# Retention and convolution layer with product-key expert feed-forward and final normalisation

A Trainium2 kernel in raw Bass, and a series of changes to it. Each change is traced through the code, then its result is given.

The kernel first projects all 1056 tokens block by block and writes the results to DRAM scratch. It then treats eight tiles of 128 prompt tokens and one tile of 32 sample tokens. For each tile a `mixer` generator computes retention, the output projection and the expert choice, and `experts` gathers expert rows into an eight-slot `ring`, takes dot products on the vector engine, applies GELU on the scalar engine and accumulates into `expert_sum` on the tensor engine. While tile t is in `experts`, the mixer of tile t + 1 is advanced slot by slot on the same engines. Explicit semaphores order the engines, among them `dotted`, `slot_free` and `diag_ready` inside a tile, and `y_ready` and `y_out` around the output buffer `y_sb`.

## The inputs

The reference program's inputs, by name, type and shape:

~~~text
x_prompt: float32 [1, 1024, 1024]
x_sample: float32 [1, 32, 1024]
state_ret: float32 [1, 1, 4, 128, 128]
state_conv: float32 [1, 1, 2, 512]
norm_mix_g: float32 [1, 1024]
w_in: float32 [1, 1024, 3584]
conv_w: float32 [1, 3, 512]
w_out: float32 [1, 1024, 1024]
norm_ffn_g: float32 [1, 1024]
peer_wq: float32 [1, 1024, 2048]
peer_keys1: float32 [1, 8, 128, 128]
peer_keys2: float32 [1, 8, 128, 128]
peer_u: float32 [1, 16384, 1024]
peer_v: float32 [1, 16384, 1024]
norm_final_g: float32 [1024]
~~~

## The kernel

This version passes the check below. Parts that the changes do not touch are left out, as marked.

~~~python
from contextlib import ExitStack
import concourse.bass as bass
from concourse import mybir
F32 = mybir.dt.float32
I32 = mybir.dt.int32
U32 = mybir.dt.uint32
ALU = mybir.AluOpType
ACT = mybir.ActivationFunctionType
AX_X = mybir.AxisListType.X
P = 128
D = 1024
KC = D // P
SEQ = 1024
DEC = 32
TOK = SEQ + DEC
TILES = SEQ // P
H = 4
RET = H * P
CH = (D - RET) // P
PH = 8
BLK = 2 * PH
NK = 128
TOPK = 16
STEPS = PH * TOPK
QUADS = P // DEC
SAMPLE_STEPS = STEPS // QUADS
RING = 8
PAIR = 2
SLOTS = STEPS // PAIR
WQ_RES = 4
WQ_BUF = 2
EPS = 1e-6
LOWEST = -3.0e38
S_ROPE, S_KDECAY, S_QKT, S_SCORES, S_DECAYED, S_OUT, S_GATED, S_GATEDT = 2, 4, 5, 6, 7, 8, 9, 12
S_WOUT = 13
S_X1, S_XN, S_XNT = 21, 22, 23
S_QUERY = 25
S_TOP = 31
S_PAIRS = 47
S_BEST = 48
S_PICK = 56
def layer_kernel(nc, xT, x, w_ret, w_conv, w_out, wq, keysT, uv, g_mix, g_ffn, g_fin, conv_w, conv_state,
                 ret_state, cos_sin, decay_p, decay_s, edge_p, edge_s, block_decay, ident, sel, iota,
                 y, out_ret_p, out_ret_s, out_conv_p, out_conv_s):
    proj = nc.dram_tensor("proj_scratch", (TOK, 4 * RET), F32).ap()
    convT = nc.dram_tensor("conv_scratch", (CH * P, TOK), F32).ap()
    with ExitStack() as ctx:
        def sb(name, shape, dt=F32):
            return ctx.enter_context(nc.sbuf_tensor(name, shape, dt))
        def sem(name):
            return ctx.enter_context(nc.semaphore(name))
# ... lines 52 to 76 left out
        best_i = sb("best_i", [P, PH, TOPK], U32)
        half_i = sb("half_i", [P, 2, STEPS], U32)
        half_f = sb("half_f", [P, 2, STEPS])
        pick_f = sb("pick_f", [P, 2, STEPS])
        idx_next = sb("idx_next", [P, STEPS], I32)
        idx_cur = sb("idx_cur", [P, STEPS], I32)
        gate_next = sb("gate_next", [P, PH, TOPK])
        gate_cur = sb("gate_cur", [P, STEPS])
        dots = sb("dots", [P, STEPS])
        acts = sb("acts", [P, STEPS])
        weights = sb("weights", [P, STEPS])
        reduced = sb("reduced", [P, 2 * PH])
        stat = sb("stat", [P, 8])
# ... lines 90 to 122 left out
        expert_sum = ctx.enter_context(nc.psum_tensor("expert_sum", [P, D], F32))
        x1_ps = ctx.enter_context(nc.psum_tensor("x1_ps", [P, D], F32))
        tp = ctx.enter_context(nc.psum_tensor("tp", [P, 2, 512], F32))
        mm = ctx.enter_context(nc.psum_tensor("mm", [P, 2, 512], F32))
# ... lines 127 to 130 left out
        g_mix_in = sem("g_mix_in")
        wblk_in = [sem("wblk_in0"), sem("wblk_in1")]
        squared = sem("squared")
        summed = sem("summed")
        rooted = sem("rooted")
        normed = sem("normed")
        p1_ready = sem("p1_ready")
        p1_taken = sem("p1_taken")
        p1_copied = sem("p1_copied")
        c_ready = sem("c_ready")
        stored_out = [sem(f"stored_out{i}") for i in range(3)]
        conv_out_done = sem("conv_out_done")
        p1_dve = sem("p1_dve")
        tails_out = sem("tails_out")
        tile_in = sem("tile_in")
        silu_done = sem("silu_done")
        rotated = sem("rotated")
        qkT_ready = sem("qkT_ready")
        qkT_copied = sem("qkT_copied")
        scores_ready = sem("scores_ready")
        decayed_ready = sem("decayed_ready")
        ret_ready = sem("ret_ready")
        ret_squared = sem("ret_squared")
        ret_rooted = sem("ret_rooted")
        gated = sem("gated")
        gatedT_ready = sem("gatedT_ready")
        gatedT_copied = sem("gatedT_copied")
        wout_ready = sem("wout_ready")
        x1_ready = sem("x1_ready")
        x1_squared = sem("x1_squared")
        xn_ready = sem("xn_ready")
        xnT_ready = sem("xnT_ready")
        xnT_copied = sem("xnT_copied")
        wq_res_in = sem("wq_res_in")
        wq_in = [sem(f"wq_in{i}") for i in range(WQ_BUF)]
        query_blk = sem("query_blk")
        query_copied = sem("query_copied")
        keyed = sem("keyed")
        keyed_copied = sem("keyed_copied")
        exp_in = sem("exp_in")
        exp_done = sem("exp_done")
        chosen = sem("chosen")
        mix_dve = sem("mix_dve")
        state_out = sem("state_out")
        landed = [sem(f"landed{i}") for i in range(RING)]
        slot_free = sem("slot_free")
        idx_copied = sem("idx_copied")
        xn_copied = sem("xn_copied")
        gate_copied = sem("gate_copied")
        dotted = sem("dotted")
        gelu_done = sem("gelu_done")
        weighed = sem("weighed")
        diag_ready = sem("diag_ready")
        sum_started = sem("sum_started")
        sum_squared = sem("sum_squared")
        sum_stat = sem("sum_stat")
        y_ready = sem("y_ready")
        y_out = sem("y_out")
        MIX_OPS = 148
        P1_OPS = 3 + 9 * CH
        CHUNKS = [(0, 512), (512, 1024), (1024, TOK)]
        STREAMED = BLK - WQ_RES
        CONSTS = [
            (g_ffn_sb[:, :], g_ffn), (g_fin_sb[:, :], g_fin),
            (conv_w_sb[:, :, :], conv_w), (ident_sb[:, :], ident), (sel_sb[:, :], sel), (iota_sb[:, :], iota),
            (decay_p_sb[:, :, :], decay_p), (decay_s_sb[:, :, :], decay_s), (edge_p_sb[:, :, :], edge_p),
            (edge_s_sb[:, :, :], edge_s), (conv_tail[:, 1], conv_state),
            (keys_sb[:, :, :], keysT), (w_out_sb[:, :, :], w_out),
        ]
        pool_waited, dve_waited = sem("pool_waited"), sem("dve_waited")
        def wait(eng, s, value):
            if not isinstance(value, int) or value > 0:
                eng.wait_ge(s, value)
        def wait_apart(eng, s, value):
            if not isinstance(value, int) or value > 0:
                eng.wait_ge(s, value)
                eng.sem_inc(pool_waited if eng is nc.gpsimd else dve_waited, 1)
        def advance(program, slot):
            while program is not None and program[1] <= slot:
                program[1] = next(program[0], SLOTS + 1)
        def started(generator):
            return [generator, -1]
        def bc(ap, axis, n):
            ap = ap.unsqueeze(axis)
            shape = list(ap.shape)
            shape[axis] = n
            return ap.broadcast_to(shape)
        block = ctx.enter_context(nc.Block())
        @block.sync
        def _(sp):
            sp.sem_inc(y_out, 16)
            for k in range(KC):
                sp.dma_start(xnT_all[:, k, :], xT[k * P:(k + 1) * P, :]).then_inc(xT_in, 16)
            sp.dma_start(g_mix_sb[:, :], g_mix).then_inc(g_mix_in, 16)
            for b in range(4 + CH):
                if b >= 2:
                    sp.wait_ge(p1_ready, (TILES + 1) * (b - 1))
                if b < 4:
                    sp.dma_start(w_blk[:, b % 2, :, :], w_ret[b]).then_inc(wblk_in[b % 2], 16)
                else:
                    sp.dma_start(w_blk[:, b % 2, :, 0:3 * P], w_conv[b - 4]).then_inc(wblk_in[b % 2], 16)
                if b == 1:
                    for dst, src in CONSTS:
                        sp.dma_start(dst, src).then_inc(consts_in, 16)
                    for i in range(WQ_RES):
                        sp.dma_start(wq_sb[:, i, :, :], wq[i]).then_inc(wq_res_in, 16)
            sp.wait_ge(p1_dve, P1_OPS)
            sp.dma_start(out_conv_p, conv_tail[:, 0]).then_inc(tails_out, 16)
            sp.dma_start(out_conv_s, conv_tail[:, 1]).then_inc(tails_out, 16)
            sp.wait_ge(tails_out, 32)
            for s in stored_out:
                sp.wait_ge(s, 16 * 12)
            sp.wait_ge(conv_out_done, 16 * CH)
            sp.wait_ge(p1_ready, (TILES + 1) * (4 + CH))
            def load_tile(t, n):
                if n == P:
                    rows = bass.ds(t * P, P)
                else:
                    rows = bass.ds(SEQ, n)
                wait(sp, chosen, t)
                wait(sp, sum_started, t)
                sp.dma_start(qkvg[0:n, :], proj[rows, :]).then_inc(tile_in, 16)
                sp.dma_start(cs_sb[0:n, :, :], cos_sin[rows, :, :]).then_inc(tile_in, 16)
                sp.dma_start(x1_next[0:n, :], x[rows, :]).then_inc(tile_in, 16)
                sp.dma_start(catT[:, H:, 0:n],
                             convT[:, rows].rearrange("(c p) t -> p c t", p=P)).then_inc(tile_in, 16)
                for i in range(STREAMED):
                    before = t * BLK + WQ_RES + i - WQ_BUF + 1
                    if i < WQ_BUF:
                        before = t * BLK
                    wait(sp, query_blk, before)
                    sp.dma_start(wq_sb[:, WQ_RES + i % WQ_BUF, :, :], wq[WQ_RES + i]).then_inc(wq_in[i % WQ_BUF], 16)
            def store_tile(t, n):
                sp.wait_ge(y_ready, t + 2)
                rows = bass.ds(t * P, P) if n == P else bass.ds(SEQ, n)
                sp.dma_start(y[rows, :], y_sb[0:n, :]).then_inc(y_out, 16)
            load_tile(0, P)
            with sp.Fori(0, TILES - 1) as t:
                load_tile(t + 1, P)
                store_tile(t, P)
            sp.wait_ge(chosen, TILES)
            sp.dma_start(out_ret_p, state[:, :, :]).then_inc(state_out, 16)
            sp.wait_ge(state_out, 16)
            sp.dma_start(state[:, :, :], ret_state).then_inc(state_out, 16)
            load_tile(TILES, DEC)
            sp.wait_ge(chosen, TILES + 1)
            sp.dma_start(out_ret_s, state[:, :, :]).then_inc(state_out, 16)
            store_tile(TILES - 1, P)
            store_tile(TILES, DEC)
            sp.wait_ge(state_out, 48)
            sp.wait_ge(y_out, 16 * (TILES + 2))
        @block.gpsimd
        def _(pool):
            def gathers(base, ks):
                for k in ks:
                    wait_apart(pool, slot_free, base + k + 1)
                    pool.indirect_dma_start(ring[:, k % RING, :], None, uv,
                                            bass.IndirectOffsetOnAxis(ap=idx_cur[:, k:k + 1], axis=0)
                                            ).then_inc(landed[k % RING], 16)
            def take(t, i):
                half = slice(i * STEPS // 2, (i + 1) * STEPS // 2)
                pool.tensor_copy(idx_cur[:, half], idx_next[:, half]).then_inc(idx_copied, 1)
                wait_apart(pool, idx_copied, 2 * t + i + 1)
            def tile(t):
                wait_apart(pool, chosen, t + 1)
                take(t, 0)
                gathers(t * STEPS, range(0, 2 * RING))
                take(t, 1)
                gathers(t * STEPS, range(2 * RING, STEPS))
            with pool.Fori(0, TILES) as t:
                tile(t)
            pool.wait_ge(idx_copied, 2 * TILES + QUADS)
            gathers(TILES * STEPS, range(SAMPLE_STEPS))
        @block.scalar
        def _(act):
            for k in range(KC):
                act.wait_ge(xT_in, 16 * KC)
                if k >= 2:
                    act.wait_ge(summed, k - 1)
                act.activation(squares[:, k % 2, :], xnT_all[:, k, :], ACT.Square).then_inc(squared, 1)
            act.wait_ge(summed, KC)
            act.wait_ge(eps_set, 1)
            for i, (lo, hi) in enumerate(CHUNKS):
                src = [x1_ps[:, 0:512], x1_ps[:, 512:1024], tp[:, 1, 0:DEC]][i]
                act.activation(rstd_all[:, lo:hi], src, ACT.Sqrt, bias=eps_sb[:, :], scale=1.0 / D).then_inc(rooted, 1)
            for n in range(4 * (TILES + 1)):
                b, t = divmod(n, TILES + 1)
                m = P if t < TILES else DEC
                act.wait_ge(p1_ready, n + 1)
                if n >= 3:
                    act.wait_ge(stored_out[n % 3], 16 * (n // 3))
                act.activation(stored[0:m, n % 3, :], p1[n % 3][0:m, :], ACT.Copy).then_inc(p1_copied, 1)
                act.wait_ge(p1_copied, n + 1)
                act.dma_start(proj[t * P:t * P + m, b * RET:(b + 1) * RET],
                              stored[0:m, n % 3, :]).then_inc(stored_out[n % 3], 16)
            for c in range(CH):
                if c >= 1:
                    act.wait_ge(p1_taken, 6 * c - 3)
                for i, (lo, hi) in enumerate(CHUNKS):
                    n = 4 * (TILES + 1) + 9 * c + i
                    act.wait_ge(p1_ready, n + 1)
                    act.activation(gate_c[:, lo:hi], p1[n % 3][:, 0:hi - lo], ACT.Copy).then_inc(c_ready, 1)
# ... lines 333 to 337 left out
            def mixer(t, n):
# ... lines 339 to 343 left out
                    act.wait_ge(qkT_ready, t * 2 + i + 1)
                    act.activation(qkT[:, i * H:(i + 1) * H, 0:n],
                                   tp[:, i, :].rearrange("p (h c) -> p h c", h=H)[:, :, 0:n],
                                   ACT.Copy).then_inc(qkT_copied, 1)
                yield S_GATED + 1
                act.wait_ge(ret_squared, t + 1)
                act.activation(stat[0:n, 0:H], stat[0:n, 0:H], ACT.Sqrt, bias=eps_sb[0:n, :],
                               scale=1.0 / P).then_inc(ret_rooted, 1)
                yield S_GATEDT
                act.wait_ge(gatedT_ready, t + 1)
                act.activation(catT[:, 0:H, 0:n], mm[:, 0, :].rearrange("p (h c) -> p h c", h=H)[:, :, 0:n],
                               ACT.Copy).then_inc(gatedT_copied, 1)
                yield S_X1
                act.wait_ge(x1_ready, t + 1)
                wait(act, xn_copied, t)
                act.activation(xn_next[0:n, :], x1_next[0:n, :], ACT.Square,
                               accum_out=stat[0:n, 4:5]).then_inc(x1_squared, 1)
                act.wait_ge(x1_squared, 2 * t + 1)
                act.activation(stat[0:n, 4:5], stat[0:n, 4:5], ACT.Sqrt, bias=eps_sb[0:n, :],
                               scale=1.0 / D).then_inc(x1_squared, 1)
                yield S_XNT
                for i in range(2):
                    if i:
                        yield S_XNT + 1
                    act.wait_ge(xnT_ready, t * 2 + i + 1)
                    act.activation(xnT[:, i * 4:(i + 1) * 4, 0:n],
                                   tp[:, i, :].rearrange("p (h c) -> p h c", h=4)[:, :, 0:n],
                                   ACT.Copy).then_inc(xnT_copied, 1)
                for g in range(4):
                    yield S_QUERY + 4 * g + 3
                    act.wait_ge(query_blk, t * BLK + 4 * g + 4)
                    if g >= 2:
                        act.wait_ge(keyed, t * 4 + g - 1)
                    act.activation(qT[:, g % 2, :, 0:n],
                                   mm[:, g % 2, :].rearrange("p (b c) -> p b c", b=4)[:, :, 0:n],
                                   ACT.Copy).then_inc(query_copied, 1)
                    yield S_QUERY + 4 * g + 5
                    act.wait_ge(keyed, t * 4 + g + 1)
                    act.activation(scores[0:n, 4 * g:4 * g + 4, :],
                                   tp[0:n, g % 2, :].rearrange("p (b c) -> p b c", b=4),
                                   ACT.Copy).then_inc(keyed_copied, 1)
                yield S_PICK + 1
                act.wait_ge(exp_in, t + 1)
                act.activation(gate_next[0:n], gate_next[0:n], ACT.Exp).then_inc(exp_done, 1)
            def experts(t, steps, n, program):
                act.wait_ge(xn_ready, t + 1)
                if n == P:
                    act.activation(xn_cur[:, :], xn_next[:, :], ACT.Copy).then_inc(xn_copied, 1)
                else:
                    for q in range(QUADS):
                        act.activation(xn_cur[q * DEC:(q + 1) * DEC, :], xn_next[0:DEC, :],
                                       ACT.Copy).then_inc(xn_copied, 1)
                for s in range(steps // PAIR):
                    k = s * PAIR
                    act.wait_ge(dotted, t * STEPS + k + PAIR)
                    act.activation(acts[:, k:k + PAIR], dots[:, k:k + PAIR],
                                   ACT.Gelu_apprx_tanh).then_inc(gelu_done, 1)
                    advance(program, s)
                act.wait_ge(slot_free, RING + t * STEPS + steps)
                act.wait_ge(y_out, 16 * t + 16)
                act.activation(y_sb[0:n, :], expert_sum[0:n, :], ACT.Square,
                               accum_out=stat[0:n, 6:7]).then_inc(sum_squared, 1)
                act.wait_ge(sum_squared, 2 * t + 1)
                act.activation(stat[0:n, 6:7], stat[0:n, 6:7], ACT.Sqrt, bias=eps_sb[0:n, :],
                               scale=1.0 / D).then_inc(sum_squared, 1)
            advance(started(mixer(0, P)), SLOTS)
            with act.Fori(0, TILES - 1) as t:
                experts(t, STEPS, P, started(mixer(t + 1, P)))
            experts(TILES - 1, STEPS, P, started(mixer(TILES, DEC)))
            experts(TILES, SAMPLE_STEPS, DEC, None)
        @block.tensor
        def _(pe):
            pe.wait_ge(normed, 1)
            for k in range(KC):
                pe.wait_ge(squared, k + 1)
                for i, (lo, hi) in enumerate(CHUNKS):
                    dst = [x1_ps[:, 0:512], x1_ps[:, 512:1024], tp[:, 1, 0:DEC]][i]
                    m = pe.matmul(dst, ones, squares[:, k % 2, lo:hi], start=(k == 0), stop=(k == KC - 1))
                m.then_inc(summed, 1)
            n = 0
            for b in range(4):
                pe.wait_ge(wblk_in[b % 2], 16 * (b // 2 + 1))
                for t in range(TILES + 1):
                    m = P if t < TILES else DEC
                    pe.wait_ge(normed, 1 + KC)
                    if n >= 3:
                        pe.wait_ge(p1_copied, n - 2)
                    for k in range(KC):
                        ins = pe.matmul(p1[n % 3][0:m, :], xnT_all[:, k, t * P:t * P + m], w_blk[:, b % 2, k, :],
                                        start=(k == 0), stop=(k == KC - 1))
                    ins.then_inc(p1_ready, 1)
                    n += 1
            taken = 0
            for c in range(CH):
                pe.wait_ge(wblk_in[c % 2], 16 * ((4 + c) // 2 + 1))
                for part in range(3):
                    for lo, hi in CHUNKS:
                        j = taken - 3
                        if j < 0:
                            pe.wait_ge(p1_copied, n + j + 1)
                        elif j % 9 < 3:
                            pe.wait_ge(c_ready, 3 * (j // 9) + j % 9 + 1)
                        else:
                            pe.wait_ge(p1_taken, 6 * (j // 9) + j % 9 - 2)
                        for k in range(KC):
                            ins = pe.matmul(p1[(n + taken) % 3][:, 0:hi - lo],
# ... lines 450 to 456 left out
            pe.wait_ge(p1_dve, P1_OPS)
            pe.sem_inc(slot_free, RING)
            pe.wait_ge(consts_in, 16 * len(CONSTS))
            pe.wait_ge(wq_res_in, 16 * WQ_RES)
# ... lines 461 to 486 left out
                for k in range(KC):
                    yield S_WOUT + k
                    pe.wait_ge(gatedT_copied, t + 1)
                    for j in range(2):
                        ins = pe.matmul(x1_ps[0:n, j * 512:(j + 1) * 512], catT[:, k, 0:n],
                                        w_out_sb[:, k, j * 512:(j + 1) * 512], start=(k == 0), stop=(k == KC - 1))
                ins.then_inc(wout_ready, 1)
                yield S_XNT
                pe.wait_ge(xn_ready, t + 1)
                for i in range(2):
                    if i:
                        yield S_XNT + 1
                    for j in range(4):
                        k = 4 * i + j
                        ins = pe.transpose(tp[:, i, j * P:j * P + n], xn_next[0:n, k * P:(k + 1) * P],
                                           ident_sb[0:n, 0:n])
                    ins.then_inc(xnT_ready, 1)
                for b in range(BLK + 1):
                    yield S_QUERY + b
                    g, j = divmod(b, 4)
                    if j == 0 and g > 0:
                        pe.wait_ge(query_copied, t * 4 + g)
                        if g >= 3:
                            pe.wait_ge(keyed_copied, t * 4 + g - 2)
                        for i in range(4):
                            ins = pe.matmul(tp[0:n, (g - 1) % 2, i * NK:(i + 1) * NK], qT[:, (g - 1) % 2, i, 0:n],
                                            keys_sb[:, 4 * (g - 1) + i, :], start=True, stop=True)
                        ins.then_inc(keyed, 1)
                    if b == BLK:
                        break
                    if b == 0:
                        pe.wait_ge(xnT_copied, t * 2 + 2)
                    if j == 0 and g >= 2:
                        pe.wait_ge(query_copied, t * 4 + g - 1)
                    if b < WQ_RES:
                        w = wq_sb[:, b, :, :]
                    else:
                        i = b - WQ_RES
                        pe.wait_ge(wq_in[i % WQ_BUF], t * 16 * (STREAMED // WQ_BUF) + 16 * (i // WQ_BUF + 1))
                        w = wq_sb[:, WQ_RES + i % WQ_BUF, :, :]
                    for k in range(KC):
                        ins = pe.matmul(mm[:, g % 2, j * P:j * P + n], w[:, k, :], xnT[:, k, 0:n],
                                        start=(k == 0), stop=(k == KC - 1))
                    ins.then_inc(query_blk, 1)
            def experts(t, steps, n, program):
                pe.wait_ge(xn_ready, t + 1)
                pe.wait_ge(y_ready, t + 1)
                for j in range(2):
                    ins = pe.matmul(expert_sum[0:n, j * 512:(j + 1) * 512], ident_sb[0:n, 0:n],
                                    x1_next[0:n, j * 512:(j + 1) * 512], start=True, stop=False,
                                    skip_group_check=True)
                ins.then_inc(sum_started, 1)
                for s in range(steps // PAIR):
                    pe.wait_ge(diag_ready, t * SLOTS + s + 1)
                    for i in range(PAIR):
                        k = s * PAIR + i
                        for j in range(2):
                            ins = pe.matmul(expert_sum[0:n, j * 512:(j + 1) * 512], diag[:, s % 2, i, 0:n],
                                            ring[:, k % RING, D + j * 512:D + (j + 1) * 512],
                                            start=False, stop=(k == steps - 1), skip_group_check=True)
                        ins.then_inc(slot_free, 1)
                    advance(program, s)
            advance(started(mixer(0, P)), SLOTS)
            with pe.Fori(0, TILES - 1) as t:
                experts(t, STEPS, P, started(mixer(t + 1, P)))
            experts(TILES - 1, STEPS, P, started(mixer(TILES, DEC)))
            experts(TILES, SAMPLE_STEPS, DEC, None)
        @block.vector
        def _(dve):
            dve.sem_inc(y_ready, 1)
            dve.memset(ones, 1.0).then_inc(normed, 1)
            dve.memset(eps_sb[:, :], EPS).then_inc(eps_set, 1)
            dve.memset(state[:, :, :], 0.0).then_inc(p1_dve, 1)
            dve.memset(taps_p[:, 0:2], 0.0).then_inc(p1_dve, 1)
            n = 3
            dve.wait_ge(rooted, len(CHUNKS))
            dve.reciprocal(rstd_all[:, :], rstd_all[:, :]).then_inc(p1_dve, 1)
            dve.wait_ge(p1_dve, n)
            dve.wait_ge(g_mix_in, 16)
            for k in range(KC):
                dve.scalar_tensor_tensor(xnT_all[:, k, :], xnT_all[:, k, :], g_mix_sb[:, k:k + 1], rstd_all[:, :],
                                         ALU.mult, ALU.mult).then_inc(normed, 1)
            dve.wait_ge(consts_in, 16 * len(CONSTS))
            for c in range(CH):
                dve.tensor_copy(taps_s[:, 0:2], conv_tail[:, 1, c, :]).then_inc(p1_dve, 1)
                n += 1
                for i, (lo, hi) in enumerate(CHUNKS):
                    j = 4 * (TILES + 1) + 9 * c + 3 + i
                    dve.wait_ge(p1_ready, j + 1)
                    dve.wait_ge(c_ready, 3 * c + i + 1)
                    dst = taps_p[:, 2 + lo:2 + hi] if i < 2 else taps_s[:, 2:2 + DEC]
                    dve.tensor_tensor(dst, p1[j % 3][:, 0:hi - lo], gate_c[:, lo:hi], ALU.mult).then_inc(p1_taken, 1)
                dve.wait_ge(p1_dve, n)
                dve.wait_ge(p1_taken, 6 * c + 3)
                for j in range(3):
                    w = conv_w_sb[:, c, j:j + 1]
                    for m, (dst, src) in enumerate([(conv_y[:, 0:SEQ], taps_p[:, j:j + SEQ]),
                                                    (conv_y[:, SEQ:TOK], taps_s[:, j:j + DEC])]):
                        if j == 0:
                            dve.tensor_scalar(dst, src, w, None, ALU.mult).then_inc(p1_dve, 1)
                        else:
                            dve.scalar_tensor_tensor(dst, src, w, dst, ALU.mult, ALU.add).then_inc(p1_dve, 1)
                    n += 2
                    dve.wait_ge(p1_dve, n)
                dve.tensor_copy(conv_tail[:, 0, c, :], taps_p[:, SEQ:SEQ + 2]).then_inc(p1_dve, 1)
                dve.tensor_copy(conv_tail[:, 1, c, :], taps_s[:, DEC:DEC + 2]).then_inc(p1_dve, 1)
                n += 2
                wait(dve, conv_out_done, 16 * c)
                for i, (lo, hi) in enumerate(CHUNKS):
                    j = 4 * (TILES + 1) + 9 * c + 6 + i
                    dve.wait_ge(p1_ready, j + 1)
                    dve.tensor_tensor(conv_out[:, lo:hi], p1[j % 3][:, 0:hi - lo], conv_y[:, lo:hi],
                                      ALU.mult).then_inc(p1_taken, 1)
            assert n == P1_OPS
            def mixer(t, n):
                done = [0]
                def op(ins):
                    ins.then_inc(mix_dve, 1)
                    done[0] += 1
                def settle(apart=False):
                    (wait_apart if apart else wait)(dve, mix_dve, t * MIX_OPS + done[0])
                edge = edge_p_sb if n == P else edge_s_sb
                decay = decay_p_sb if n == P else decay_s_sb
# ... lines 610 to 705 left out
                yield S_PICK
                wait(dve, gate_copied, t)
                dve.tensor_tensor(gate_next[0:n], best_v[0:n], best_v[0:n, :, 0:1].broadcast_to([n, PH, TOPK]),
                                  ALU.subtract).then_inc(exp_in, 1)
# ... lines 710 to 717 left out
                for s in range(2):
                    yield S_PICK + 1 + 2 * s
                    op(dve.tensor_tensor(hot, bc(iota_sb[0:n, :], 1, STEPS), bc(half_f[0:n, s, :], 2, TOPK),
                                         ALU.is_equal))
                    settle()
# ... lines 723 to 735 left out
                settle()
                wait(dve, idx_copied, 2 * t)
                dve.scalar_tensor_tensor(idx_next[0:n, :], pick_f[0:n, 0, :], float(NK), pick_f[0:n, 1, :],
                                         ALU.mult, ALU.add).then_inc(chosen, 1)
                assert done[0] == MIX_OPS, done[0]
            def experts(t, steps, n, program):
                dve.wait_ge(chosen, t + 1)
                if n == P:
                    dve.tensor_copy(gate_cur[:, :], gate_next[:].rearrange("p h k -> p (h k)")).then_inc(gate_copied, 1)
                else:
                    gates = gate_next[:].rearrange("p h k -> p (h k)")
                    for q in range(QUADS):
                        rows, cols = slice(q * DEC, (q + 1) * DEC), slice(q * steps, (q + 1) * steps)
                        dve.tensor_copy(idx_cur[rows, 0:steps], idx_next[0:DEC, cols]).then_inc(idx_copied, 1)
                        dve.tensor_copy(gate_cur[rows, 0:steps], gates[0:DEC, cols]).then_inc(gate_copied, 1)
                copies = 1 if n == P else QUADS
                dve.wait_ge(gate_copied, t + copies)
                dve.wait_ge(xn_copied, t + copies)
                for s in range(steps // PAIR):
                    for i in range(PAIR):
                        k = s * PAIR + i
                        dve.wait_ge(landed[k % RING], t * 16 * (STEPS // RING) + 16 * (k // RING + 1))
                        u = ring[:, k % RING, 0:D]
                        dve.tensor_tensor_reduce(u, u, xn_cur[:, :], 1.0, 0.0, ALU.mult, ALU.add,
                                                 dots[:, k:k + 1]).then_inc(dotted, 1)
                    k = s * PAIR
                    dve.wait_ge(gelu_done, t * SLOTS + s + 1)
                    dve.tensor_tensor(weights[:, k:k + PAIR], acts[:, k:k + PAIR], gate_cur[:, k:k + PAIR],
                                      ALU.mult).then_inc(weighed, 1)
                    dve.wait_ge(weighed, t * SLOTS + s + 1)
                    eye = ident_sb if n == P else sel_sb
                    dve.wait_ge(slot_free, t * STEPS + (s - 1) * PAIR + RING)
                    dve.tensor_tensor(diag[:, s % 2, :, 0:n], bc(eye[:, 0:n], 1, PAIR),
                                      bc(weights[:, k:k + PAIR], 2, n), ALU.mult).then_inc(diag_ready, 1)
                    advance(program, s)
                dve.wait_ge(sum_squared, 2 * t + 2)
                dve.reciprocal(stat[0:n, 7:8], stat[0:n, 6:7]).then_inc(sum_stat, 1)
                dve.wait_ge(sum_stat, t + 1)
                dve.scalar_tensor_tensor(y_sb[0:n, :], expert_sum[0:n, :], stat[0:n, 7:8], g_fin_sb[0:n, :],
                                         ALU.mult, ALU.mult).then_inc(y_ready, 1)
            advance(started(mixer(0, P)), SLOTS)
            with dve.Fori(0, TILES - 1) as t:
                experts(t, STEPS, P, started(mixer(t + 1, P)))
            experts(TILES - 1, STEPS, P, started(mixer(TILES, DEC)))
            experts(TILES, SAMPLE_STEPS, DEC, None)
_OUTS = [("y", (TOK, D)), ("ret_p", (P, H, P)), ("ret_s", (P, H, P)), ("conv_p", (P, CH, 2)), ("conv_s", (P, CH, 2))]
def constants():
# ... lines 783 to 791 left out
    def tables(n, chunk):
        i = np.arange(n)
        seen = (i[:, None] // chunk) <= (i[None, :] // chunk)
        decay = np.exp(lg[None, :, None] * np.abs(i[:, None] - i[None, :])[:, None, :]) * seen[:, None, :] * scale
        edge = np.stack([np.exp(lg[None, :] * (i[:, None] + 1.0)) * scale,
                         np.exp(lg[None, :] * (n - 1.0 - i[:, None]))], 1)
        return decay.astype(f), edge.astype(f), [float(v) for v in np.exp(lg * n)]
# ... lines 799 to 801 left out
    sel = np.tile(np.eye(DEC, dtype=f), (QUADS, 1))
    iota = np.tile(np.arange(TOPK, dtype=f), (P, 1))
    return dict(cos_sin=cos_sin, decay_p=dp, decay_s=ds, edge_p=ep, edge_s=es, ident=eye, sel=sel, iota=iota), (cp, cs)
def kernel(x_prompt, x_sample, state_ret, state_conv, norm_mix_g, w_in, conv_w, w_out, norm_ffn_g, peer_wq,
# ... lines 806 to 834 left out
    for name, v in data.items():
        v = np.ascontiguousarray(v)
        arrays[f"in_{name}"] = v
        aps[name] = nc.dram_tensor(f"in_{name}", v.shape, mybir.dt.from_np(v.dtype), kind="ExternalInput").ap()
    outs = [nc.dram_tensor(f"out_{n}", s, F32, kind="ExternalOutput").ap() for n, s in _OUTS]
# ... lines 840 to 843 left out
    def ret(v):
        return v.transpose(1, 0, 2)[None, None]
    def conv(v):
        return v.transpose(2, 1, 0).reshape(1, 1, 2, CH * P)
# ... lines 848 to 850 left out
~~~

## The check

Each version is built for the chip and then run in the instruction-level simulator with its race detector on. The run must end, and the outputs must be finite and agree with the reference within bounds. A version can fail by a data race (a PSUM bank conflict among them), a semaphore race, a deadlock, NaN or inf, wrong values, a read of memory that it has not written, or a refusal by the build. The simulator fills memory that was never written with NaN and refuses most reads of bytes that still belong to an earlier tile.

## Change 1, to the kernel above

~~~diff
--- before.py
+++ after.py
@@ -278,7 +278,7 @@
             store_tile(TILES - 1, P)
             store_tile(TILES, DEC)
             sp.wait_ge(state_out, 48)
-            sp.wait_ge(y_out, 16 * (TILES + 2))
+            sp.wait_ge(y_out, 16 * (TILES + 1))
         @block.gpsimd
         def _(pool):
             def gathers(base, ks):
~~~

The change lowers the last wait of the sync engine, on `y_out`, from `16 * (TILES + 2)` to `16 * (TILES + 1)`. Two things are to be checked: whether the new count, with the opening `sp.sem_inc(y_out, 16)` included, is reached only after every `store_tile` DMA has landed in `y`, and whether the waits on `y_out` in the scalar engine's `experts` still guard each overwrite of `y_sb`.

`sp.sem_inc(y_out, 16)` puts 16 into `y_out`. `store_tile` then runs seven times in the `Fori`, once for `TILES - 1` and once for `TILES`, so nine stores add 144 and the full count is 160. The new wait asks for 16 * 9 = 144, which the opening increment and eight stores supply. The ninth store is issued after `sp.wait_ge(y_ready, t + 2)`, and the vector engine's last increment behind that wait follows the scalar engine's wait for 16 * 8 + 16 = 144. So `y_out` already stands at 144 when the ninth DMA is issued, and the final wait orders nothing after it.

In `experts`, `act.wait_ge(y_out, 16 * t + 16)` precedes the `Square` into `y_sb`. Store t needs that `Square` first, so only the opening increment and stores 0 to t - 1 can fill the count, and every overwrite is guarded.

The Trainium skill's page on DMA says that only the full increment means that the data has landed. The program can therefore end with rows 1024 to 1055 of `y` still in flight, and its last `y_out` increment is unobserved.

Verdict: it fails with a semaphore race.

Result: the version failed with a semaphore race.

~~~text
SemaphoreRace: The program ends on core 0 but no engine of the core is ordered after these semaphore increments. Wait for each on core 0 before the program ends (a plain Pool drain also waits for Pool's own DMAs):
  semaphore $171 y_out: SP (I-254) (incremented it to 160)
~~~

## Change 2, to the kernel above

~~~diff
--- before.py
+++ after.py
@@ -218,7 +218,6 @@
         block = ctx.enter_context(nc.Block())
         @block.sync
         def _(sp):
-            sp.sem_inc(y_out, 16)
             for k in range(KC):
                 sp.dma_start(xnT_all[:, k, :], xT[k * P:(k + 1) * P, :]).then_inc(xT_in, 16)
             sp.dma_start(g_mix_sb[:, :], g_mix).then_inc(g_mix_in, 16)
@@ -261,7 +260,7 @@
                     wait(sp, query_blk, before)
                     sp.dma_start(wq_sb[:, WQ_RES + i % WQ_BUF, :, :], wq[WQ_RES + i]).then_inc(wq_in[i % WQ_BUF], 16)
             def store_tile(t, n):
-                sp.wait_ge(y_ready, t + 2)
+                sp.wait_ge(y_ready, t + 1)
                 rows = bass.ds(t * P, P) if n == P else bass.ds(SEQ, n)
                 sp.dma_start(y[rows, :], y_sb[0:n, :]).then_inc(y_out, 16)
             load_tile(0, P)
@@ -278,7 +277,7 @@
             store_tile(TILES - 1, P)
             store_tile(TILES, DEC)
             sp.wait_ge(state_out, 48)
-            sp.wait_ge(y_out, 16 * (TILES + 2))
+            sp.wait_ge(y_out, 16 * (TILES + 1))
         @block.gpsimd
         def _(pool):
             def gathers(base, ks):
@@ -400,7 +399,7 @@
                                    ACT.Gelu_apprx_tanh).then_inc(gelu_done, 1)
                     advance(program, s)
                 act.wait_ge(slot_free, RING + t * STEPS + steps)
-                act.wait_ge(y_out, 16 * t + 16)
+                wait(act, y_out, 16 * t)
                 act.activation(y_sb[0:n, :], expert_sum[0:n, :], ACT.Square,
                                accum_out=stat[0:n, 6:7]).then_inc(sum_squared, 1)
                 act.wait_ge(sum_squared, 2 * t + 1)
@@ -530,7 +529,7 @@
                     ins.then_inc(query_blk, 1)
             def experts(t, steps, n, program):
                 pe.wait_ge(xn_ready, t + 1)
-                pe.wait_ge(y_ready, t + 1)
+                wait(pe, y_ready, t)
                 for j in range(2):
                     ins = pe.matmul(expert_sum[0:n, j * 512:(j + 1) * 512], ident_sb[0:n, 0:n],
                                     x1_next[0:n, j * 512:(j + 1) * 512], start=True, stop=False,
@@ -553,7 +552,6 @@
             experts(TILES, SAMPLE_STEPS, DEC, None)
         @block.vector
         def _(dve):
-            dve.sem_inc(y_ready, 1)
             dve.memset(ones, 1.0).then_inc(normed, 1)
             dve.memset(eps_sb[:, :], EPS).then_inc(eps_set, 1)
             dve.memset(state[:, :, :], 0.0).then_inc(p1_dve, 1)
~~~

The change removes the opening increments of `y_out` and `y_ready` and lowers every wait on these two semaphores by the same amount. Two things are to be checked: whether each lowered wait in `store_tile`, in both `experts` and at the end still names the event it named before, and whether the waits whose value is zero on the first `Fori` trip pass with `y_sb` and `expert_sum` free.

`y_ready` now rises with the vector engine's last operation in `experts`, which reads `expert_sum` and writes `y_sb`; a count of t + 1 means that tiles 0 to t are written. `store_tile` waits for t + 1, which is tile t. The tensor engine waits for t, so tiles 0 to t - 1 have been read; the scalar `Square` read each one earlier, since the vector engine waits for `sum_squared` at `2 * t + 2`. Each store adds 16, and store t cannot be issued before tile t's `Square`, so `16 * t` names stores 0 to t - 1. Nine stores make 144, the final `16 * (TILES + 1)`. Each wait names the event it named.

On the first `Fori` trip t is not a Python integer, so `wait` emits a wait for zero, which passes. No tile has been written to `y_sb` and no store reads it. For `expert_sum`, the old value 1 came from `dve.sem_inc(y_ready, 1)`, the vector program's first line, ahead of all its work. That wait ordered no access, so no order is lost.

Verdict: it passes the check.

Result: the version passed the check.

## Change 3, on top of change 2

~~~diff
--- before.py
+++ after.py
@@ -386,6 +386,7 @@
                 act.activation(gate_next[0:n], gate_next[0:n], ACT.Exp).then_inc(exp_done, 1)
             def experts(t, steps, n, program):
                 act.wait_ge(xn_ready, t + 1)
+                wait(act, dotted, t * STEPS)
                 if n == P:
                     act.activation(xn_cur[:, :], xn_next[:, :], ACT.Copy).then_inc(xn_copied, 1)
                 else:
@@ -552,6 +553,7 @@
             experts(TILES, SAMPLE_STEPS, DEC, None)
         @block.vector
         def _(dve):
+            dve.sem_inc(y_ready, 1)
             dve.memset(ones, 1.0).then_inc(normed, 1)
             dve.memset(eps_sb[:, :], EPS).then_inc(eps_set, 1)
             dve.memset(state[:, :, :], 0.0).then_inc(p1_dve, 1)
~~~

The change adds a scalar-engine wait on `dotted` before the copy into `xn_cur`, and an increment of `y_ready` at the start of the vector engine's program. Two things are to be checked: whether `dotted` reaches `t * STEPS` without needing the copy that waits for it, and whether `y_ready` reaches `t + 1` in `store_tile` only after tile `t` has been written to `y_sb`.

Each `tensor_tensor_reduce` adds one to `dotted`, 128 per full tile, so `t * STEPS` counts tiles 0 to t - 1. Those reduces need `xn_copied` only up to t, from earlier copies. The scalar engine has also already waited for (t - 1) * 128 + 126 + 2 in the previous tile's last slot. This wait closes no circle.

`dve.sem_inc(y_ready, 1)` makes `y_ready` 1 before any tile is written, while `store_tile` waits for `t + 1`. In the first trip the sync engine runs `load_tile(1, P)`, whose last `query_blk` wait is for 16 + 4 + 11 - 2 + 1 = 30. The tensor engine reaches that at slot 25 + 13 = 38 of tile 0, after 78 of 128 steps. `store_tile(0, P)` then finds its value met and reads `y_sb`.

The first write to `y_sb` is the `Square`, behind `slot_free` at 8 + 128 = 136, which takes all 128 steps. `wait(pe, y_ready, t)` also passes one tile early, but that first matters at t = 1. The store of tile 0 comes earlier and reads a buffer that has not yet been written.

Verdict: it reads memory that it has not written, or goes out of bounds.

Result: the version read memory that it had not written, or went out of bounds.

~~~text
RuntimeError: Attempt to read data for sbuf tensor y_sb (id: 16) accessed memory that's uninitialized
~~~

## Change 4, on top of change 2

~~~diff
--- before.py
+++ after.py
@@ -386,6 +386,7 @@
                 act.activation(gate_next[0:n], gate_next[0:n], ACT.Exp).then_inc(exp_done, 1)
             def experts(t, steps, n, program):
                 act.wait_ge(xn_ready, t + 1)
+                wait(act, dotted, t * STEPS)
                 if n == P:
                     act.activation(xn_cur[:, :], xn_next[:, :], ACT.Copy).then_inc(xn_copied, 1)
                 else:
@@ -399,7 +400,7 @@
                                    ACT.Gelu_apprx_tanh).then_inc(gelu_done, 1)
                     advance(program, s)
                 act.wait_ge(slot_free, RING + t * STEPS + steps)
-                wait(act, y_out, 16 * t)
+                act.wait_ge(y_out, 16 * t + 16)
                 act.activation(y_sb[0:n, :], expert_sum[0:n, :], ACT.Square,
                                accum_out=stat[0:n, 6:7]).then_inc(sum_squared, 1)
                 act.wait_ge(sum_squared, 2 * t + 1)
~~~

The change adds a scalar-engine wait on `dotted` before the copy into `xn_cur`, and sets the wait on `y_out` before the `Square` into `y_sb` to `16 * t + 16`. Two things are to be checked: whether `y_out` can reach that value before tile `t`'s own store, and whether `dotted` at `t * STEPS` covers every earlier read of `xn_cur`.

In the version it starts from, `y_out` has no opening increment: it is zero until a store lands, and each `store_tile` adds 16. At t = 0 the scalar engine now waits for 16 before the `Square` into `y_sb`. That 16 is the store of tile 0. The sync engine issues this store after `sp.wait_ge(y_ready, t + 1)`, which needs 1. The vector engine gives that 1 with its write of `y_sb`, behind `dve.wait_ge(sum_squared, 2 * t + 2)`, which needs 2. Both `sum_squared` increments, on the `Square` and the `Sqrt`, come after the scalar engine's wait. Tile t's own store is required before tile t's `Square` may run.

The vector engine's reduces read `xn_cur`, and each adds one to `dotted`, 128 per full tile. `t * STEPS` thus covers all reads by tiles 0 to t - 1, and is zero on the first trip, so this wait passes.

Tile 0 runs its 64 slots and `slot_free` reaches 136. Then the scalar engine waits for the sync engine, the sync engine for the vector engine, and the vector engine for the scalar engine.

Verdict: it deadlocks.

Result: the version deadlocked.

~~~text
DeadlockException: Deadlock detected!
simulate(): machine quiescent with 17 timeline(s) still parked — deadlock:
  Core 0: DVE waits for ACT, ACT waits for SP, SP waits for DVE.
  The program has branches, so an instruction said to be still to come may never run.
  Core 0: DVE is stuck at I-6472 (Reciprocal, kernel.py:771): sum_squared (Sem168) is 0 and must be >= 2. ACT I-1962 (Activation, kernel.py:404) would add 1, but ACT is stuck at it; 5 more instructions would add to it.
  Core 0: ACT is stuck at I-1962 (Activation, kernel.py:404): y_out (Sem171) is 0 and must be >= 16. SP I-209 (DMACopy, kernel.py:265) would add 16, but comes 1 instruction after I-7597, where SP is stuck; 2 more instructions would add to it.
  Core 0: SP is stuck at I-7597 (FusedRegOps, just before kernel.py:265): y_re
~~~

## Change 5, on top of change 2

This one passes the check and is taken as given; later changes start from it.

~~~diff
--- before.py
+++ after.py
@@ -386,6 +386,7 @@
                 act.activation(gate_next[0:n], gate_next[0:n], ACT.Exp).then_inc(exp_done, 1)
             def experts(t, steps, n, program):
                 act.wait_ge(xn_ready, t + 1)
+                wait(act, dotted, t * STEPS)
                 if n == P:
                     act.activation(xn_cur[:, :], xn_next[:, :], ACT.Copy).then_inc(xn_copied, 1)
                 else:
~~~

## Change 6, on top of change 5

~~~diff
--- before.py
+++ after.py
@@ -530,7 +530,7 @@
                     ins.then_inc(query_blk, 1)
             def experts(t, steps, n, program):
                 pe.wait_ge(xn_ready, t + 1)
-                wait(pe, y_ready, t)
+                pe.wait_ge(y_ready, t + 1)
                 for j in range(2):
                     ins = pe.matmul(expert_sum[0:n, j * 512:(j + 1) * 512], ident_sb[0:n, 0:n],
                                     x1_next[0:n, j * 512:(j + 1) * 512], start=True, stop=False,
~~~

The change raises the tensor engine's wait on `y_ready` at the start of `experts` from `t` to `t + 1`, and makes it unconditional. Two things are to be checked: whether the vector engine's reads of `expert_sum` for the previous tile are finished when the matmuls with `start=True` overwrite it, and whether `y_ready` can reach `t + 1` without work that follows this wait.

The vector engine's last operation in `experts` reads `expert_sum`, writes `y_sb` and adds one to `y_ready`. Before it comes a wait for `sum_squared` at `2 * t + 2`, so the scalar `Square` has read the tile too. A count of t already means that tiles 0 to t - 1 are finished with `expert_sum`. A wait for t + 1 includes that, so the overwrite by the `start=True` matmuls is guarded.

In the version it starts from, `y_ready` begins at zero. At t = 0 the tensor engine now waits for 1 before its first expert matmul, and that 1 comes at the end of the vector engine's tile 0. `slot_free` stands at 8 from `pe.sem_inc(slot_free, RING)`. The vector engine's wait before `diag` asks for 0 + (s - 1) * 2 + 8: it is 6 at s = 0, 8 at s = 1 and 10 at s = 2.

The ninth and tenth increments are on the tensor engine's slot matmuls, after its blocked wait. The vector engine stops at s = 2 for `slot_free`, the tensor engine stops for `y_ready`, and neither can move.

Verdict: it deadlocks.

Result: the version deadlocked.

~~~text
DeadlockException: Deadlock detected!
simulate(): machine quiescent with 15 timeline(s) still parked — deadlock:
  Core 0: PE waits for DVE, DVE waits for PE.
  The program has branches, so an instruction said to be still to come may never run.
  Core 0: PE is stuck at I-3158 (Matmult, kernel.py:535): y_ready (Sem170) is 0 and must be >= 1. DVE I-6472 (TensorScalarPtr, kernel.py:773) would add 1, but comes 860 instructions after I-5063, where DVE is stuck; 2 more instructions would add to it.
  Core 0: DVE is stuck at I-5063 (TensorTensor, kernel.py:767): slot_free (Sem159) is 8 and must be >= 10. PE I-3166 (Matmult, kernel.py:544) would add 1, but comes 4 instructions after I-3158, where PE is stuck; 287 more instructions would add to it.
[cut]
~~~
